# A change to a kernel

A Trainium2 kernel in raw Bass. Each change is traced through the code before it is run; then its result is given, and at the end why.

## The inputs

From the reference program:

~~~python
D_MODEL = 1024
BATCH = 1
SEQ = 2048
DEPTH = 1
DEC_BATCH = 8
DEC_SEQ = 8
PAST_LEN = 4096
PAGE_SIZE = 128
MIX_WIDTH = D_MODEL
ATT_HEADS = 8
ATT_KV_HEADS = 2
ATT_HEAD_DIM = 64
ATT_GROUP = ATT_HEADS // ATT_KV_HEADS
WINDOW = 128
ATT_BLOCK = WINDOW
ATT_SCALE = ATT_HEAD_DIM ** -0.5
ML_HEADS = 4
ML_V_DIM = 128
ML_QK_DIM = 64
ML_CHUNK = 64
ML_SCALE = ML_QK_DIM ** -0.5
D_FF = 2816
CONV_W = 3
EPS = 1e-6
ATT_Q_W = ATT_HEADS * ATT_HEAD_DIM
ATT_KV_W = ATT_KV_HEADS * ATT_HEAD_DIM
ML_QK_W = ML_HEADS * ML_QK_DIM
ML_V_W = ML_HEADS * ML_V_DIM
IN_WIDTH = ATT_Q_W + 2 * ATT_KV_W + 2 * ML_QK_W + 2 * ML_V_W + 2 * ML_HEADS
kernel_name = "hymba_swa_sink_mlstm_convffn_step"
_drawn_inputs = setup_inputs
def setup_inputs(seed: int = 0) -> dict:
    key = jax.random.key(seed)
    ks = jax.random.split(key, 24)
    f32 = jnp.float32
    nrm = lambda k, shape, s: jax.random.normal(k, shape, f32) * s
    b_gates = jnp.concatenate([
        nrm(ks[11], (DEPTH, ML_HEADS), 0.1),
        3.0 + nrm(ks[12], (DEPTH, ML_HEADS), 0.5)], axis=-1)
    return {
        "x_prompt": nrm(ks[0], (BATCH, SEQ, D_MODEL), 1.0),
        "x_sample": nrm(ks[1], (DEC_BATCH, DEC_SEQ, D_MODEL), 1.0),
        "cache_attn_k": nrm(ks[2], (DEPTH, DEC_BATCH, WINDOW, ATT_KV_HEADS, ATT_HEAD_DIM), 1.0),
        "cache_attn_v": nrm(ks[3], (DEPTH, DEC_BATCH, WINDOW, ATT_KV_HEADS, ATT_HEAD_DIM), 1.0),
        "state_mlstm_C": nrm(ks[4], (DEPTH, DEC_BATCH, ML_HEADS, ML_V_DIM, ML_QK_DIM), 0.1),
        "state_mlstm_n": nrm(ks[5], (DEPTH, DEC_BATCH, ML_HEADS, ML_QK_DIM), 0.1),
        "state_mlstm_m": nrm(ks[6], (DEPTH, DEC_BATCH, ML_HEADS), 1.0),
        "cache_ffn_conv": nrm(ks[7], (DEPTH, DEC_BATCH, CONV_W - 1, D_FF), 1.0),
        "norm_mix_w": 1.0 + nrm(ks[8], (DEPTH, D_MODEL), 0.02),
        "w_in": nrm(ks[9], (DEPTH, D_MODEL, IN_WIDTH), D_MODEL ** -0.5),
        "b_gates": b_gates,
        "q_norm_w": 1.0 + nrm(ks[13], (DEPTH, ATT_HEAD_DIM), 0.02),
        "k_norm_w": 1.0 + nrm(ks[14], (DEPTH, ATT_HEAD_DIM), 0.02),
        "sinks": nrm(ks[15], (DEPTH, ATT_HEADS), 0.5),
        "ml_norm_w": 1.0 + nrm(ks[16], (DEPTH, ML_V_W), 0.02),
        "w_out": nrm(ks[17], (DEPTH, MIX_WIDTH, D_MODEL), MIX_WIDTH ** -0.5),
        "norm_ffn_w": 1.0 + nrm(ks[18], (DEPTH, D_MODEL), 0.02),
        "w_ffn_in": nrm(ks[19], (DEPTH, D_MODEL, 2 * D_FF), D_MODEL ** -0.5),
        "conv_w": nrm(ks[20], (DEPTH, CONV_W, D_FF), CONV_W ** -0.5),
        "conv_b": nrm(ks[21], (DEPTH, D_FF), 0.02),
        "w_down": nrm(ks[22], (DEPTH, D_FF, D_MODEL), D_FF ** -0.5),
    }
def setup_inputs(seed=0):
    import zlib
    import numpy as np
    out = dict(_drawn_inputs(seed))
    spreads = {}
    factors = {'q_norm_w': 8.0,
     'k_norm_w': 2.9,
     'sinks': 64.0,
     'ml_norm_w': 6.984,
     'norm_ffn_w': 2.904,
     'conv_b': 5.636}
    for name, (base, spread) in spreads.items():
        noise = np.random.default_rng([zlib.crc32(name.encode()), seed]).standard_normal(out[name].shape)
        drawn = base * np.exp(spread * noise) if base else spread * noise
        out[name] = __import__('jax').numpy.asarray(drawn.astype(out[name].dtype))
    for name, factor in factors.items():
        out[name] = (out[name] * factor).astype(out[name].dtype)
    return out
~~~

## The kernel

This version passes the check below. Parts that the changes do not touch are left out, as marked.

~~~python
from contextlib import ExitStack
import concourse.bass as bass
from concourse import mybir
F32 = mybir.dt.float32
F32R = mybir.dt.float32r
ALU = mybir.AluOpType
ACT = mybir.ActivationFunctionType
AX = mybir.AxisListType.X
P = 128
D = 1024
KC = D // P
SEQ = 2048
NT = SEQ // P
SB, ST = 8, 8
NS = SB * ST
HQ, HKV, HD = 8, 2, 64
GQ = HQ // HKV
WIN = 128
MH, MQK, MV = 4, 64, 128
MVE = MV + 1
FF = 2816
FC = FF // P
CW = 3
# ... lines 24 to 27 left out
ATT_W = HQ * HD + 2 * HKV * HD
# ... lines 29 to 31 left out
MLQ = MH * MQK
MLV = MH * MV
ML_W = 2 * MLQ + 2 * MLV
GATES = 2 * MH
IN_W = ATT_W + ML_W + GATES
ML_G = 3
ML_GW = ML_W // ML_G
ML_SAMPLE_AT = 14
class Tile:
    def __init__(self, i, c):
        self.i, self.c, self.p = i, c, c % 2
    @property
    def n(self):
        return 2 * self.i + self.c
    @property
    def h(self):
        return self.i + self.c // 2
    def __add__(self, k):
        return Tile(self.i, self.c + k)
    def __sub__(self, k):
        return Tile(self.i, self.c - k)
def wait(eng, sem, value):
    if isinstance(value, int) and value <= 0:
        return
    eng.wait_ge(sem, value)
class Steps:
    def __init__(self, sem, per=1):
        self.sem, self.per = sem, per
    def mark(self, ins):
        ins.then_inc(self.sem, 1)
    def wait(self, eng, tile, step=None):
        step = self.per - 1 if step is None else step
        wait(eng, self.sem, self.per * tile.n + step + 1)
class Landed:
    def __init__(self, sems, per=1):
        self.sems, self.per = sems, per
    def mark(self, dma, tile):
        dma.then_inc(self.sems[tile.p], 16)
    def wait(self, eng, tile):
        wait(eng, self.sems[tile.p], 16 * self.per * (tile.h + 1))
def mm3(nc, out, a_hi, a_lo, b_hi, b_lo, first, last):
    nc.tensor.matmul(out, a_hi, b_hi, start=first, stop=False)
    nc.tensor.matmul(out, a_hi, b_lo, start=False, stop=False)
    return nc.tensor.matmul(out, a_lo, b_hi, start=False, stop=last)
# ... lines 76 to 85 stand in the diff
        at = (self.nc.sbuf_base + 31) // 32 * 32
        raw = self.sb(f"{name}_raw", shape)
        return raw, self.nc.alloc_sbuf_tensor_at(f"{self.tag}_{name}_lo", shape, F32R, offset=at)
    def sem(self, name):
        self.sems.append(self.nc.alloc_semaphore(name=f"{self.tag}_{name}"))
        return self.sems[-1]
    def steps(self, name, per=1):
        return Steps(self.sem(name), per)
    def landed(self, name, per=1):
        return Landed([self.sem(f"{name}0"), self.sem(f"{name}1")], per)
# ... lines 96 to 98 left out
class Weight:
    def __init__(self, keep, name, width, gates=0):
        self.width, self.main = width, width - gates
        at = (keep.nc.sbuf_base + 31) // 32 * 32
        self.offset = at
        raw = keep.sb(f"{name}_raw", [P, KC * width])
        self.raw = raw[:, :].rearrange("p (c n) -> p c n", c=KC)
        self.lo_buf = keep.nc.alloc_sbuf_tensor_at(f"{keep.tag}_{name}_lo", [P, KC * width], F32R, offset=at)
        self.lo = self.lo_buf[:, :].rearrange("p (c n) -> p c n", c=KC)
        self.landed = [keep.sem(f"{name}_landed{n}") for n in range(KC // 2)]
        self.gates_landed = keep.sem(f"{name}_gates_landed")
    def load(self, sp, src):
        for c in range(KC):
            sp.dma_start(self.raw[:, c, 0:self.main], src[c * P:(c + 1) * P, :]).then_inc(self.landed[c // 2], 16)
    def load_gates(self, sp, src):
        sp.dma_start(self.raw[:, :, self.main:self.width], src.rearrange("(c p) n -> p c n", p=P)).then_inc(self.gates_landed, 16)
    def use(self, k, name):
        self.hi_buf = k.sb(f"{name}_hi", [P, KC * self.width], F32R)
        self.hi = self.hi_buf[:, :].rearrange("p (c n) -> p c n", c=KC)
        self.sems(k, name)
    def use_over(self, k, offset):
# ... lines 120 to 122 left out
        self.sems(k, "next")
    def sems(self, k, name):
# ... lines 125 to 151 left out
class MlstmStart:
    POOL_CHUNKS, DVE_CHUNKS = (1, 4), (0, 2, 3, 5, 6, 7)
    def __init__(self, ahead, m_dram):
        self.w = Weight(ahead, "ml_w", ML_W)
        self.h_in = ahead.landed("ml_h_in")
        self.proj = ahead.steps("ml_proj", ML_G)
        self.z_ready = ahead.steps("ml_z_ready", ML_G)
        self.os = ahead.sb("os", [P, 4, HD])
        self.os_out = ahead.sem("os_out")
        self.gz = ahead.sb("gz", [P, 2, NT + 1, MH])
        self.m_dram = m_dram
    def use_over(self, k, w_offset, h_offset, x_offset):
        self.w.use_over(k, w_offset)
        self.h_offset, self.z_offset = h_offset, x_offset
        self.hh = k.nc.alloc_sbuf_tensor_at("att_next_hh", [P, 2, 2, D], F32R, offset=h_offset)
        self.z = k.nc.alloc_sbuf_tensor_at("att_next_z", [P, 2, ML_W], F32, offset=x_offset)
        self.cols_offset = x_offset + 2 * ML_W * 4
        self.cols = k.nc.alloc_sbuf_tensor_at("att_next_cols", [P, 5 * NT * MH], F32, offset=self.cols_offset)
        self.rows = k.nc.alloc_sbuf_tensor_at("att_next_rows", [P, 5 * P], F32, offset=self.cols_offset + 5 * NT * MH * 4)
    def load_h(self, sp, h_dram, t):
        self.h_in.mark(sp.dma_start(self.hh[:, t.p, :, :].bitcast(F32), h_dram[bass.ds(t.n, 1)].rearrange("a p b n -> (a p) b n")), t)
    def project_hi(self, nc, pe, bank, c):
        if c == 0:
            self.h_in.wait(pe, Tile(0, 0))
        pe.wait_ge(self.w.rounded, c + 1)
        at = slice(c * P, (c + 1) * P)
        for part in range(2):
            for g in range(ML_G):
                nc.tensor.matmul(bank[g][:, :], self.hh[:, 0, part, at], self.w.hi[:, c, g * ML_GW:(g + 1) * ML_GW],
                                 start=c == 0 and part == 0, stop=False)
    def project_lo(self, nc, pe, bank, c):
        at = slice(c * P, (c + 1) * P)
        if c in self.POOL_CHUNKS:
            pe.wait_ge(self.w.split_pool, self.POOL_CHUNKS.index(c) + 1)
        else:
            pe.wait_ge(self.w.split, self.DVE_CHUNKS.index(c) + 1)
        for g in range(ML_G):
            ins_ = nc.tensor.matmul(bank[g][:, :], self.hh[:, 0, 0, at], self.w.lo[:, c, g * ML_GW:(g + 1) * ML_GW],
                                    start=False, stop=c == KC - 1)
            if c == KC - 1:
                self.proj.mark(ins_)
    def keep_z(self, nc, act, bank, g):
        t = Tile(0, 0)
        self.proj.wait(act, t, g)
        self.z_ready.mark(nc.scalar.activation(self.z[:, 0, g * ML_GW:(g + 1) * ML_GW], bank[g][:, :], ACT.Copy))
def store_os(sp, o_dram, start):
# ... lines 198 to 205 left out
class Rooms:
    def __init__(self, nc, base):
        self.nc, self.base, self.end = nc, base, 0
# ... lines 209 to 215 left out
class OutStart:
    def __init__(self, nc, k, base):
        r = self.rooms = Rooms(nc, base)
        self.SET, self.T_SET = KC * 2 * P * 4, 3 * KH * P * 4
        self.A_BYTES = 7 * KH * HM * 4
        self.A_TAIL = self.A_BYTES - 7 * KH * GROUPS[0].H * 4
        self.at_b_hi0, self.at_t_hi0, self.at_small = r.room(self.SET), r.room(self.T_SET), r.room(832)
        self.at_w = r.room(2 * KC * D * 4 + 32)
        self.at_b1 = r.room(2 * self.SET + 2 * self.T_SET)
        self.at_a, self.at_a_hi = r.room(self.A_BYTES), r.room(self.A_BYTES)
        self.at_b0, self.at_t0 = r.room(self.SET), r.room(self.T_SET)
        chunks = lambda a: a[:, :].rearrange("p (c n) -> p c n", c=KC)
        self.w_raw, self.w_lo = (chunks(a) for a in r.twin("w", self.at_w, [P, KC * D]))
        self.w_hi = chunks(r.put("w_hi", self.at_w + KC * D * 4, [P, KC * D], F32R))
        self.o = r.put("o", self.at_a, [P, 2, D])
        self.x1 = r.put("x1", self.at_a_hi + self.A_BYTES - self.A_TAIL, [P, 2, D])
        self.norm_w = r.put("norm_w", self.at_b1, [P, D])
        self.o_hi = [r.put(f"o_hi{n}", self.at_b1 + (12 + 8 * n) * D, [P, D], F32R) for n in range(2)]
        self.o_lo = [r.put(f"o_lo{n}", self.at_b1 + (16 + 8 * n) * D, [P, D], F32R) for n in range(2)]
        self.w_landed = [k.sem(f"w_landed{n}") for n in range(KC // 2)]
        self.w_rounded, self.w_ready, self.norm_in = k.sem("w_rounded"), k.sem("w_ready"), k.sem("norm_in")
        self.o_in, self.x_in = k.landed("o_in"), k.landed("x_in")
        self.o_turned, self.o_rounded, self.o_split = k.steps("o_turned", 2), k.steps("o_rounded", 2), k.steps("o_split", 2)
        self.proj = k.steps("proj", 2)
        self.ml_o_out, self.state_out = k.landed("ml_o_out"), k.sem("state_out")
    def load_o(self, sp, p, o_dram):
        self.o_in.mark(sp.dma_start(self.o[0:p.rows, p.p, :], o_dram[p.row:p.row + p.rows, :]), p)
# ... lines 243 to 257 left out
    def turn_o(self, nc, pe, banks, ident):
        p = Position(0)
        self.o_in.wait(pe, p)
        for b in range(2):
            for c in range(4):
                ins_ = nc.tensor.transpose(banks[b][:, c * P:(c + 1) * P], self.o[:, 0, (b * 4 + c) * P:(b * 4 + c + 1) * P], ident[:, :])
# ... lines 264 to 284 left out
class Constants:
    def __init__(self, nc, C, ins, k):
        self.nc, self.C, self.ins = nc, C, ins
        self.built, self.landed, self.mix_in = k.sem("built"), k.sem("landed"), k.sem("mix_in")
        self.count = 0
    def load_mix(self, sp):
        sp.dma_start(self.C["norm_mix"][:, :], self.ins["norm_mix_w"][0:1, :].partition_broadcast(P)).then_inc(self.mix_in, 16)
    def load(self, sp):
        nc, C, ins, landed = self.nc, self.C, self.ins, self.landed
        for dst, src in (
            (C["q_norm"], ins["q_norm_w"][0:1, :].partition_broadcast(P)),
            (C["k_norm"], ins["k_norm_w"][0:1, :].partition_broadcast(P)),
            (C["ml_norm"], ins["ml_norm_w"][0:1, :].partition_broadcast(P)),
            (C["gate_bias"], ins["b_gates"][0:1, :].partition_broadcast(P)),
        ):
            sp.dma_start(dst[:, :], src).then_inc(landed, 16)
        for n in range(4):
            at = SLOT_HEAD[2 * n]
            sp.dma_start(C["sinks"][:, 2 * n:2 * n + 2], ins["sinks"][0:1, at:at + 2].partition_broadcast(P)).then_inc(landed, 16)
        with nc.allow_non_contiguous_dma(reason="a few gate biases and sinks"):
            sp.dma_start(C["sink_rows"][0:GQ, :], ins["sinks"][0, :].rearrange("(k j) -> j k", j=GQ)).then_inc(landed, 16)
        self.loads = 16 * 9
# ... lines 307 to 313 left out
    def build_first(self, pool):
        nc, C = self.nc, self.C
        self.done(nc.gpsimd.memset(C["ident"][:], 0.0))
        self.done(nc.gpsimd.memset(C["mhalf"][:], -0.5))
        self.select(pool, C["ident"][:, :], [[-1, P]], 0, 1, 1.0)
    FIRST = 3
    ALL = 26
    def build_rest(self, pool):
        nc, C = self.nc, self.C
# ... lines 323 to 337 left out
        self.select(pool, C["mask_s8"][:, :], [[-1, WIN + ST]], WIN, 1, NEG, op=ALU.is_ge)
        self.select(pool, C["blk"][:, :], [[-ST, SB]], 0, 1, 0.0, op=ALU.is_ge, in_=C["ones"][0:NS, 0:SB])
# ... lines 340 to 348 stand in the diff
        h_offset = (nc.sbuf_base + 31) // 32 * 32
        h_hi = k.sb("h_hi", [P, 2, D], F32R)
# ... lines 351 to 357 left out
        z = k.sb("z", [P, 2, ATT_W])
# ... lines 359 to 424 left out
        o_ready = k.steps("o_ready")
# ... lines 426 to 447 left out
        def h_bank(t, b):
# ... lines 449 to 455 stand in the diff
                x_normed.wait(sp, t - 2)
# ... lines 457 to 460 left out
            def store_h(t):
                h_split.wait(sp, t)
                cols = slice(0, D)
                if t.c == NT:
                    for part, src in ((0, h_hi), (1, h_lo)):
                        h_out.mark(sp.dma_start(h_dram[NT, :, part, :].rearrange("p (c r) -> p c r", c=KC)[:, :, 0:NS],
                                                src[:, t.p, :].bitcast(F32).rearrange("p (c r) -> p c r", c=KC)[:, :, 0:NS]), t)
                    return
                h_out.mark(sp.dma_start(h_dram[bass.ds(t.n, 1), :, 0, :].rearrange("a p n -> (a p) n"), h_hi[:, t.p, cols].bitcast(F32)), t)
                h_out.mark(sp.dma_start(h_dram[bass.ds(t.n, 1), :, 1, :].rearrange("a p n -> (a p) n"), h_lo[:, t.p, cols].bitcast(F32)), t)
            def store_o(t):
                o_ready.wait(sp, t)
                o_out.mark(sp.dma_start(o_dram[bass.ds(t.n * P, P), 0:QW], o[:, t.p, :]), t)
# ... lines 474 to 476 left out
            w.load(sp, ins["w_in"][0][:, 0:ATT_W])
            with nc.allow_non_contiguous_dma(reason="eight gate columns"):
                w.load_gates(sp, ins["w_in"][0][:, IN_W - GATES:IN_W])
            const.load(sp)
            def load_caches():
                sp.dma_start(ck[:, :, :], ins["cache_attn_k"][0].rearrange("b s k d -> s b (k d)")).then_inc(s_in, 16)
                sp.dma_start(cv[:, :, :], ins["cache_attn_v"][0].rearrange("b s k d -> s b (k d)")).then_inc(s_in, 16)
                for b_ in range(SB):
                    for cache, out in ((ins["cache_attn_k"], outs["k_sample"]), (ins["cache_attn_v"], outs["v_sample"])):
                        sp.dma_start(out[0, b_, 0:WIN - ST].rearrange("s k d -> s (k d)"),
                                     cache[0, b_, ST:WIN].rearrange("s k d -> s (k d)")).then_inc(s_out, 16)
            def period(t):
# ... lines 489 to 495 left out
                if static and t.c == 1:
                    load_ahead(sp)
# ... lines 498 to 503 left out
            start.load_h(sp, h_dram, Tile(0, 0))
            start.load_h(sp, h_dram, Tile(0, 1))
            z_ready.wait(sp, samp)
            for b_ in range(SB):
                sp.dma_start(vnew[:, b_, :], z[b_ * ST:(b_ + 1) * ST, samp.p, QW + KVW:ATT_W]).then_inc(s_vnew, 16)
            store_o(Tile(0, NT - 2))
            sp.wait_ge(g_dve, 15)
            sp.dma_start(start.m_dram.rearrange("t (h p) -> (t h) p", h=MH), g_neg).then_inc(g_out, 16)
            sp.dma_start(outs["m_prompt"][0], g_starts[:, GR:GR + MH]).then_inc(g_out, 16)
# ... lines 513 to 515 left out
            sp.dma_start(outs["v_prompt"][0, 0].rearrange("s k d -> s (k d)"), v[:, last.c % 3, :]).then_inc(v_out, 16)
            for b_ in range(SB):
                sp.dma_start(outs["v_sample"][0, b_, WIN - ST:WIN].rearrange("s k d -> s (k d)"),
                             z[b_ * ST:(b_ + 1) * ST, samp.p, QW + KVW:ATT_W]).then_inc(s_out, 16)
            qk_normed.wait(sp, samp)
            for b_ in range(SB):
                sp.dma_start(outs["k_sample"][0, b_, WIN - ST:WIN].rearrange("s k d -> s (k d)"),
# ... lines 523 to 531 left out
        @block.tensor
        def _(pe):
            def turn_h(t):
# ... lines 535 to 539 left out
                for b in range(2):
                    for c in range(4):
                        ins_ = nc.tensor.transpose(h_bank(t, b)[:, c * P:c * P + r],
                                                   hn[0:r, (b * 4 + c) * P:(b * 4 + c + 1) * P], C["ident"][0:r, 0:r])
# ... lines 544 to 563 left out
            def turn_p(t, first=False, banks=range(4)):
                s_exp.wait(pe, t, banks[0] // 2)
                for b in banks:
                    for hh in range(2):
                        h = 2 * b + hh
                        for part in ((1,) if first else (0, 1)):
                            at = hh * 256 + part * P
                            ins_ = nc.tensor.transpose(bank[4 + b][:, at:at + P],
                                                       s[:, h * 256 + part * P:h * 256 + (part + 1) * P], C["ident"][:, :])
# ... lines 573 to 577 left out
                    ins_ = nc.tensor.transpose(bank[2][:, j * P:j * P + r], qn[0:r, j * P:(j + 1) * P], C["ident"][0:r, 0:r])
                qk_turned.mark(ins_)
                qk_turned.mark(nc.tensor.transpose(bank[3][:, 0:r], kn[0:r, :], C["ident"][0:r, 0:r]))
# ... lines 581 to 634 left out
                ins_ = nc.tensor.transpose(bank[2][0:GR, n * P:(n + 1) * P], gz[:, n, 0:NT, :].rearrange("p t h -> p (t h)"), C["ident"][:, :])
# ... lines 636 to 642 left out
                    ins_ = nc.tensor.transpose(bank[b][:, c * P:(c + 1) * P], ck[:, b * 4 + c, :], C["ident"][:, :])
# ... lines 644 to 646 left out
            o_ready.wait(pe, last - 1)
            for j in range(GQ):
                ins_ = nc.tensor.transpose(bank[2][:, j * P:j * P + NS], qn[0:NS, j * P:(j + 1) * P], C["ident"][0:NS, 0:NS])
            qk_turned.mark(ins_)
            qk_turned.mark(nc.tensor.transpose(bank[3][:, 0:NS], kn_s[:, :], C["ident"][0:NS, 0:NS]))
# ... lines 652 to 672 left out
                ins_ = nc.tensor.transpose(bank[4][0:1, n * GR:(n + 1) * GR], src[:, P - 1:P], C["ident"][0:GR, 0:GR])
# ... lines 674 to 677 left out
            nc.tensor.transpose(bank[4][0:GR, 2 * GR:2 * GR + 1], g_starts[:, 0:GR], C["ident"][0:1, 0:1]).then_inc(g_pe, 1)
# ... lines 679 to 683 left out
                nc.tensor.transpose(bank[6][:, g * P:(g + 1) * P], ss[:, g, 0:WIN], C["ident"][:, :])
                ins_ = nc.tensor.transpose(bank[7][0:ST, g * P:(g + 1) * P], ss[:, g, WIN:WIN + ST], C["ident"][:, :])
# ... lines 686 to 691 left out
                nc.tensor.transpose(bank[5][:, n * GR:(n + 1) * GR], g_r[n], C["ident"][0:GR, 0:GR])
# ... lines 693 to 695 left out
            o_ready.wait(pe, last)
# ... lines 697 to 706 left out
        def _(act):
# ... lines 708 to 758 left out
            def period(t):
                static = isinstance(t.i, int)
                ahead = not (static and t.c + 2 > NT)
# ... lines 762 to 798 left out
        def _(dve):
# ... lines 800 to 908 left out
            def decays():
                dve.wait_ge(g_act, 3)
                nc.vector.tensor_scalar(g_diag, C["ident"][0:GR, 0:GR], g_r[1][:, P - 1:P], None, ALU.mult).then_inc(g_dve, 1)
# ... lines 912 to 934 left out
            def period(t):
                static = isinstance(t.i, int)
                ahead = not (static and t.c + 2 > NT)
                if ahead:
                    var_x(t + 2)
                if ahead:
# ... lines 941 to 945 left out
                if ahead:
# ... lines 947 to 1000 left out
        @block.gpsimd
        def _(pool):
            def rstd_x(t):
                r = rows(t)
                x_var.wait(pool, t)
                x_rstd.mark(nc.gpsimd.tensor_tensor(xr[0:r, :], xvar[0:r, :], C["mhalf"][0:r, 0:1], ALU.pow))
            def keep_v(t):
                r = rows(t)
                v_kept.mark(nc.gpsimd.tensor_tensor(v[0:r, t.c % 3, :], z[0:r, t.p, QW + KVW:ATT_W], C["ones"][0:r, 0:KVW], ALU.mult))
# ... lines 1010 to 1014 left out
            def rstd_z(t):
                r = rows(t)
                z_var.wait(pool, t)
                z_rstd.mark(nc.gpsimd.tensor_tensor(qr[0:r, :], qvar[0:r, :], C["mhalf"][0:r, :], ALU.pow))
# ... lines 1019 to 1037 left out
            def period(t):
# ... lines 1039 to 1044 left out
                if static and t.c == NT - 1:
                    qk_turned.wait(pool, t)
                    pool.dma_start(outs["k_prompt"][0, 0].rearrange("s k d -> s (k d)"), kn[:, :]).then_inc(k_out, 16)
# ... lines 1048 to 1059 stand in the diff
        k.sb("w_rest", [P, (start.h_offset - w.hi_offset) // 4 - KC * w.width])
        assert (nc.sbuf_base + 31) // 32 * 32 == start.h_offset
        k.sb("hh", [P, 2, 2, D], F32R)
        assert (nc.sbuf_base + 31) // 32 * 32 == start.z_offset
        k.sb("z", [P, 2, ML_W])
# ... lines 1065 to 1078 left out
        CT = k.sb("CT", [P, 2, MVE])
# ... lines 1080 to 1107 left out
        h_done = k.steps("h_done")
# ... lines 1109 to 1115 left out
        o_ready = k.steps("o_ready")
        o_out = first.ml_o_out
        state_zero = k.sem("state_zero")
        prompt_turned, prompt_kept = k.sem("prompt_turned"), k.sem("prompt_kept")
# ... lines 1120 to 1144 left out
        R = k.sb("rows", [MH, 4, NS])
# ... lines 1146 to 1157 left out
        Cp = k.sb("Cp", [P, 2 * P])
# ... lines 1159 to 1162 left out
            ins_.then_inc(ev[name], 1)
        DELTA = (6, 4, 2, 3)
# ... lines 1165 to 1171 stand in the diff
                if n >= 2:
                    capped.wait(sp, Tile(0, n - 2))
                sp.dma_start(neg_m[:, n % 2, :], start.m_dram[n:n + 1, :].partition_broadcast(P)).then_inc(m_in[n % 2], 16)
            def load_h(t):
                proj.wait(sp, t - 2)
                dst = hh[:, t.p, :, :].bitcast(F32)
                if is_sample(t):
                    cut = lambda x_: x_.rearrange("p a (c r) -> p (a c) r", r=P)[:, :, 0:NS]
                    h_in.mark(sp.dma_start(cut(dst), cut(h_dram[NT])), t)
                else:
                    n = token_tile(t)
                    h_in.mark(sp.dma_start(dst, h_dram[n:n + 1].rearrange("a p b n -> (a p) b n")), t)
            def store_o(t):
                o_ready.wait(sp, t)
                r, at = rows(t), token_tile(t) * P
                o_out.mark(sp.dma_start(o_dram[at:at + r, QW:QW + MLV], o[0:r, t.p, :]), t)
# ... lines 1188 to 1193 left out
            store_os(sp, o_dram, start)
            def store_sample_state():
                sp.wait_ge(ev["mscan"], SB)
                with nc.allow_non_contiguous_dma(reason="32 stabilisers"):
                    sp.dma_start(outs["m_sample"][0].rearrange("b h -> h b"),
                                 m_s[:, :].rearrange("h (b t) -> h b t", t=ST)[:, :, ST - 1]).then_inc(ev["out"], 16)
                sp.wait_ge(ev["nn"], 2)
                sp.dma_start(outs["n_sample"][0].rearrange("b h d -> b (h d)"), nn[:, :]).then_inc(ev["out"], 16)
                for hd in range(MH):
                    sp.wait_ge(ev["Cn"], hd + 1)
                    sp.dma_start(outs["C_sample"][0, :, hd].rearrange("b v d -> v b d"), Cn[:, hd]).then_inc(ev["out"], 16)
            def load_out_start():
# ... lines 1206 to 1208 left out
                first.load_o(sp, Position(0), o_dram)
                first.load_w(sp, ins)
                first.load_o(sp, Position(1), o_dram)
# ... lines 1212 to 1230 left out
        @block.tensor
        def _(pe):
# ... lines 1233 to 1243 left out
            def turn(t):
                r = rows(t)
                state.wait(pe, t - 1)
                for n in range(4):
                    ins_ = nc.tensor.transpose(bank[2][:, n * P:n * P + r], z[0:r, t.p, QM + n * P:QM + (n + 1) * P], C["ident"][0:r, 0:r])
                turned.mark(ins_)
            def scores(t):
# ... lines 1251 to 1256 left out
                for j in range(2):
                    for n in range(2):
                        part, at = slice(n * MQK, (n + 1) * MQK), slice(j * P, (j + 1) * P)
                        ins_ = nc.tensor.matmul(bank[(4, 7)[n]][:, j * MVE:(j + 1) * MVE], q_T[part, at], CT[part, j, :], start=True, stop=True)
# ... lines 1261 to 1272 left out
            def turn_gates():
                inter_kept.wait(pe, samp - 1)
                for n in range(2):
                    ins_ = nc.tensor.transpose(bank[4][0:MH, n * NS:(n + 1) * NS], gz[0:NS, n, NT, :], C["ident"][0:NS, 0:NS])
                sig(ins_, "gates_turned")
            def turn_states(q):
                for n in range(4):
                    b_, j = (4 * q + n) // 2, (4 * q + n) % 2
                    ins_ = nc.tensor.transpose(bank[5 + q % 2][:, n * P:(n + 1) * P],
                                               C0[:, b_ * MH + 2 * j:b_ * MH + 2 * j + 2, :].rearrange("v h d -> v (h d)"), C["ident"][:, :])
                sig(ins_, "C0_turned")
            def turn_normalisers():
                for j in range(2):
                    ins_ = nc.tensor.transpose(bank[7][:, j * SB:(j + 1) * SB], n0[:, j * P:(j + 1) * P], C["ident"][0:SB, 0:SB])
# ... lines 1287 to 1302 left out
                    nc.tensor.transpose(bank[7][0:NS, n * MH:(n + 1) * MH], R[:, n, :], C["ident"][0:MH, 0:MH])
# ... lines 1304 to 1306 left out
                sig(nc.tensor.transpose(bank[7][0:SB, 16 + MH * SB:16 + MH * SB + MH], sc, C["ident"][0:MH, 0:MH]), "spread")
# ... lines 1308 to 1332 left out
                    ins_ = nc.tensor.transpose(bank[5][0:NS, hd * P:(hd + 1) * P], iT[:, hd, :], C["ident"][:, :])
# ... lines 1334 to 1345 left out
                    ins_ = nc.tensor.transpose(bank[4][:, j * P:(j + 1) * P], CT[:, j, 0:MV], C["ident"][:, :])
# ... lines 1347 to 1393 left out
        def _(act):
# ... lines 1395 to 1418 left out
            def keep_inter(t):
                inter.wait(act, t)
                h_done.wait(act, t - 1)
# ... lines 1422 to 1445 left out
            def keep_num_s():
                h_done.wait(act, samp - 1)
# ... lines 1448 to 1493 left out
            nc.scalar.activation(Cp[:, :], bank[4][:, 0:2 * P], ACT.Copy).then_inc(prompt_kept, 1)
        @block.vector
        def _(dve):
# ... lines 1497 to 1542 left out
            def gate_out(t):
                r = rows(t)
                o_exp.wait(dve, t)
                o_ready.wait(dve, t - 1)
# ... lines 1547 to 1717 left out
        @block.gpsimd
        def _(pool):
# ... lines 1720 to 1733 left out
            def square_h(t):
                r = rows(t)
                o_ready.wait(pool, t - 1)
                h_done.wait(pool, t)
                h_square.mark(nc.gpsimd.tensor_tensor(hq[0:r, :], h[0:r, :], h[0:r, :], ALU.mult))
            def rstd_h(t):
# ... lines 1740 to 1742 left out
                h_rstd.mark(nc.gpsimd.tensor_tensor(hr[0:r, :], hvar[0:r, :], C["mhalf"][0:r, 0:MH], ALU.pow))
# ... lines 1744 to 1747 left out
            def period(t):
                keep_v(t)
                weigh_k(t)
                square_h(t)
                rstd_h(t)
                weigh_h(t)
            pool.wait_ge(state_zero, 1)
            tiles_each(period, 0, NT + 1)
        return Cp, CT
class Position(Tile):
    def __init__(self, n):
        super().__init__(0, n)
    def __add__(self, k):
        return Position(self.c + k)
# ... lines 1762 to 1784 left out
class Group:
    def __init__(self, index, base, prompt, samples, item):
        self.index, self.base, self.pn, self.sample = index, base, prompt, samples > 0
        self.TG = prompt + samples
        self.H = self.TG // 2
        self.ntile = (self.TG + P - 1) // P
        self.items = [(j, g) for j in range(self.ntile) for g in range(2)]
        self.NI = len(self.items)
        self.item = item
        self.ahead = 6 if self.sample else 4
# ... lines 1795 to 1798 left out
NP = FC // 2
# ... lines 1800 to 1806 left out
B11, B21, B22, T1, T2, T3, T4 = range(7)
PRODUCTS = ((A11, B11, 0), (S2, T2, 1), (A12, B21, 0), (S3, T3, 1), (S1, T1, 2), (A22, T4, 1), (S4, B22, 2))
# ... lines 1809 to 1815 stand in the diff
    TG = max(G.TG for G in groups)
    ntile = max(G.ntile for G in groups)
    HEAD = CW - 1
# ... lines 1819 to 1826 left out
    conv_rows = put("conv_rows", at_a_hi, [SB * (CW - 1) + CW + 1, FF])
# ... lines 1828 to 1850 left out
    conv_s = acc[:, ntile - 1, 0:FC * NSC]
    rows_s = acc[:, ntile - 1, FC * NSC:FC * NSC + 3 * P]
    rows_p = b_raw[1][0:FC * HEAD, 0:P]
# ... lines 1854 to 1899 left out
    s_dram = h2_dram[:, 1].rearrange("p c n -> p (c n)")
# ... lines 1901 to 1954 left out
    def kept_parts(p, b):
# ... lines 1956 to 1959 left out
        for half in range(2):
            lo, hi = max(at_, half * G.H), min(end_, (half + 1) * G.H)
            if lo < hi:
# ... lines 1963 to 1969 stand in the diff
            o_turned.wait(sp, p - 2)
            first.load_o(sp, p, o_dram)
# ... lines 1972 to 1974 left out
        def store_x1(p):
            x_normed.wait(sp, p)
            x1_out.mark(sp.dma_start(x1_dram[p.tile, 0:p.rows, :], x1[0:p.rows, p.p, :]), p)
        def store_h(p):
            h_kept.wait(sp, p)
            n = slice(KH * p.paired, KC)
            sp.dma_start(h2_dram[:, 0, n, p.row:p.row + P], h_of(p)[:, :].rearrange("p (c r) -> p c r", r=P)[:, n, :]).then_inc(h_out, 16)
# ... lines 1982 to 1987 left out
        def store_y(G, j):
            w_added(sp, (G, NP - 1), 2 * j + 1)
            if G.tile(j) == NT:
                sp.dma_start(outs["y_sample"].rearrange("b t d -> (b t) d"), acc[0:NS, j, :]).then_inc(y_out[j], 16)
            else:
                sp.dma_start(outs["y_prompt"][0, G.base + j * P:G.base + (j + 1) * P, :], acc[:, j, :]).then_inc(y_out[j], 16)
        def load_acc(G, j):
# ... lines 1995 to 1997 left out
            sp.dma_start(acc[0:r, j, :], x1_dram[G.tile(j), 0:r, :]).then_inc(acc_in[j], 16)
# ... lines 1999 to 2014 left out
        def load_next_a(G):
            last = (groups[G.index - 1], NP - 1)
            free = (6, 9, 10, 12, 13, 13, 13) if G.index == 1 else range(7, 14)
            for slot in A_ORDER:
                w_prod(sp, last, free[slot])
                if slot in (A11, A12, A22):
                    part, col = slot != A11, G.base + G.H * (slot == A22)
                    src = h2_dram[:, 0, part * KH:(part + 1) * KH, col:col + G.H]
# ... lines 2023 to 2025 left out
        def store_conv_s():
            sp.wait_ge(rows_kept, 2)
            dst = outs["conv_sample"][0].rearrange("b c (f k) -> f (b c) k", k=P)
            for q in range(3):
                n = min(8, FC - 8 * q)
                sp.dma_start(dst[8 * q:8 * q + n], rows_s[0:n * NSC, q * P:(q + 1) * P]).then_inc(rows_out, 16)
        load_o(positions[2])
        Cp, CT = prompt_state
        for j in range(2):
            for hd in range(2):
                sp.dma_start(outs["C_prompt"][0, 0, 2 * j + hd], Cp[:, j * P + hd * MQK:j * P + (hd + 1) * MQK]).then_inc(first.state_out, 16)
                with nc.allow_non_contiguous_dma(reason="a normaliser of 64"):
                    sp.dma_start(outs["n_prompt"][0, 0, 2 * j + hd, :].rearrange("(d a) -> d a", a=1),
                                 CT[hd * MQK:(hd + 1) * MQK, j, MV:MVE]).then_inc(first.state_out, 16)
        sp.wait_ge(first.state_out, 16 * 8)
        first.ml_o_out.wait(sp, Tile(0, NT))
        first.ml_o_out.wait(sp, Tile(0, NT - 1))
        sp.dma_start(conv_rows[0:SB * (CW - 1), :], ins["cache_ffn_conv"][0].rearrange("b c f -> (b c) f")).then_inc(rows_in, 16)
        sp.dma_start(conv_rows[SB * (CW - 1):SB * (CW - 1) + CW, :], ins["conv_w"][0]).then_inc(rows_in, 16)
        sp.dma_start(conv_rows[SB * (CW - 1) + CW:SB * (CW - 1) + CW + 1, :], ins["conv_b"][0:1, :]).then_inc(rows_in, 16)
        for p in positions:
            if p.c >= 1:
                store_x1(p - 1)
                if 2 <= p.c + 1 <= LAST_AT:
                    load_x(p + 1)
                if (p - 2).paired:
                    store_s(p - 2)
            if 1 <= p.c <= LAST_AT - 2:
                load_o(p + 2)
            if p.c == SAMPLE_AT + 1:
                load_b(0, 0)
            if p is final:
# ... lines 2058 to 2101 left out
        sp.dma_start(outs["conv_prompt"][0, 0].rearrange("c (f k) -> f c k", k=P), rows_p).then_inc(rows_out, 16)
# ... lines 2103 to 2107 left out
    @block.tensor
    def _(pe):
        def turn_o(p):
            o_in.wait(pe, p)
            for b in range(2):
                o_split.wait(pe, p - 1, b)
                for c in range(4):
                    ins_ = nc.tensor.transpose(bank[2 + b][:, c * P:c * P + p.rows],
                                               o[0:p.rows, p.p, (b * 4 + c) * P:(b * 4 + c + 1) * P], ident[0:p.rows, 0:p.rows])
                o_turned.mark(ins_)
        def turn_h(p):
            x_normed.wait(pe, p)
            for b in range(2):
                h_kept.wait(pe, p - 1, b)
                for c in range(4):
                    ins_ = nc.tensor.transpose(bank[4 + b][:, c * P:c * P + p.rows],
                                               hn[0:p.rows, (b * 4 + c) * P:(b * 4 + c + 1) * P], ident[0:p.rows, 0:p.rows])
# ... lines 2125 to 2133 left out
        def turn_rows():
            pe.wait_ge(rows_in, 48)
            n = SB * (CW - 1) + CW + 1
            for f in range(FC):
                ins_ = nc.tensor.transpose(bank[6][:, f * n:(f + 1) * n], conv_rows[:, f * P:(f + 1) * P], ident[0:n, 0:n])
# ... lines 2139 to 2197 left out
        def turn_conv_p():
            w_tail(pe, LAST, 0)
            pe.wait_ge(rows_kept, 2)
            nc.tensor.transpose(bank[3][0:FC * HEAD, 0:P], halo[:, :], ident[:, :]).then_inc(rows_turned, 1)
# ... lines 2202 to 2227 left out
    def _(act):
# ... lines 2229 to 2305 left out
        def keep_conv_s():
            act.wait_ge(rows_turned, 1)
            nc.scalar.activation(rows_s[:, 0:2 * P], bank[3][:, 0:2 * P], ACT.Copy).then_inc(rows_kept, 1)
            n = FC * NSC - 2 * P
            nc.scalar.activation(rows_s[0:n, 2 * P:3 * P], bank[3][0:n, 2 * P:3 * P], ACT.Copy).then_inc(rows_kept, 1)
        def keep_conv_p():
            act.wait_ge(rows_turned, 2)
            nc.scalar.activation(rows_p, bank[3][0:FC * HEAD, 0:P], ACT.Copy).then_inc(rows_kept, 1)
# ... lines 2314 to 2354 left out
                round_d(r, 1)
        for p in positions:
            if p is not final:
                round_o(p + 1)
            if p.c == 1:
                act.wait_ge(first.state_out, 16 * 8)
                first.ml_o_out.wait(act, Tile(0, NT))
                first.ml_o_out.wait(act, Tile(0, NT - 1))
            if p is final:
                w_s_made(act, final.pair - 1, 3)
# ... lines 2365 to 2385 left out
    @block.vector
    def _(dve):
# ... lines 2388 to 2525 left out
        for p in positions:
            add_x(p, 0)
            if p.c == 3:
                dve.wait_ge(rows_laid, 1)
                nc.vector.tensor_copy(conv_cols[:, :], bank[6][:, 0:FC * CC]).then_inc(cols_laid, 1)
# ... lines 2531 to 2549 left out
        for q in range(3):
            for n in range(max(G.ahead, 4 * q), 4 * q + 4):
# ... lines 2552 to 2556 left out
    @block.gpsimd
    def _(pool):
        def rstd_x(p):
            x_normed.wait(pool, p - 1)
            x_var.wait(pool, p)
            x_rstd.mark(nc.gpsimd.tensor_tensor(xr[0:p.rows, :], xvar[0:p.rows, :], mhalf[0:p.rows, 0:1], ALU.pow))
# ... lines 2563 to 2604 left out
        def heads(r):
            G, i = r
            w_made(pool, before(r), 1)
            nc.gpsimd.tensor_copy(cc[:, :, :], conv_cols[:, 2 * i * CC:2 * (i + 1) * CC].rearrange("p (x c) -> p x c", x=2)).then_inc(cols_kept, 1)
            if G.index == 0:
                ins_ = nc.gpsimd.memset(gp[:, :, 0:HEAD], 0.0)
            else:
                ins_ = nc.gpsimd.tensor_copy(gp[:, :, 0:HEAD], halo[:, 2 * i * HEAD:2 * (i + 1) * HEAD].rearrange("p (x c) -> p x c", x=2))
# ... lines 2613 to 2616 left out
        def tails(r):
# ... lines 2618 to 2625 left out
            nc.gpsimd.tensor_copy(halo[:, 2 * i * HEAD:2 * (i + 1) * HEAD].rearrange("p (x c) -> p x c", x=2),
# ... lines 2627 to 2655 left out
def constant_buffers(nc, ctx):
    def sb(name, shape):
        return ctx.enter_context(nc.sbuf_tensor(name, shape, F32))
    names = {
        "mask": [P, 4 * P], "cap": [P, P], "cap64": [NS, NS], "sel_head": [MH, MH * P], "sel_t": [ST, P],
        "sel_j": [GQ, P], "mask_s8": [ST, WIN + ST], "blk": [NS, SB], "ones": [P, P],
        "norm_mix": [P, D], "ml_norm": [P, MLV], "q_norm": [P, HD], "k_norm": [P, HD],
# ... lines 2663 to 2668 stand in the diff
        def kept(name, shape):
            return outer.enter_context(nc.sbuf_tensor(name, shape, F32))
# ... lines 2671 to 2698 stand in the diff
_OUTS = [("y_prompt", (1, SEQ, D)), ("y_sample", (SB, ST, D)),
         ("k_prompt", (1, 1, WIN, HKV, HD)), ("v_prompt", (1, 1, WIN, HKV, HD)),
         ("C_prompt", (1, 1, MH, MV, MQK)), ("n_prompt", (1, 1, MH, MQK)), ("m_prompt", (1, 1, MH)),
         ("conv_prompt", (1, 1, CW - 1, FF)),
         ("k_sample", (1, SB, WIN, HKV, HD)), ("v_sample", (1, SB, WIN, HKV, HD)),
         ("C_sample", (1, SB, MH, MV, MQK)), ("n_sample", (1, SB, MH, MQK)), ("m_sample", (1, SB, MH)),
         ("conv_sample", (1, SB, CW - 1, FF))]
def kernel(**inputs):
# ... lines 2707 to 2712 left out
    for name in _INS:
        a = _np.ascontiguousarray(inputs[name])
        arrays[f"in_{name}_dram"] = a
        args.append(nc.dram_tensor(f"in_{name}_dram", a.shape, _mybir.dt.from_np(a.dtype), kind="ExternalInput").ap())
    for name, shape in _OUTS:
        results.append(nc.dram_tensor(f"out_{name}_dram", shape, F32, kind="ExternalOutput").ap())
    h_dram = nc.dram_tensor("h_parts", (NT + 1, P, 2, D), F32, kind="Internal").ap()
    o_dram = nc.dram_tensor("mixed", (SEQ + NS, D), F32, kind="Internal").ap()
    x1_dram = nc.dram_tensor("x1", (NT + 1, P, D), F32, kind="Internal").ap()
    h2_dram = nc.dram_tensor("h2_parts", (P, 2, KC, SEQ + NS), F32, kind="Internal").ap()
    trunk_step(nc, dict(zip(_INS, args)), {n: r for (n, _), r in zip(_OUTS, results)}, h_dram, o_dram, x1_dram, h2_dram)
    r = _run(nc, [arrays], core_ids=[0])
    return tuple(r.results[0][f"out_{name}_dram"] for name, _ in _OUTS)
~~~

## The check

Each version is built for the chip and then run in the instruction-level simulator with its race detector on. The run must end, and the outputs must be finite and agree with the reference within bounds. A version can fail by a data race, a semaphore race, a deadlock, NaN or inf, wrong values, a read of memory that it has not written, or a refusal by the build. The simulator fills memory that was never written with NaN and refuses most reads of bytes that still belong to an earlier tile. The race detector takes semaphore waits and drains, with what follows from them, as order. Queue order serves between TensorE's matmuls and transposes, except in the row-tile case below; on another engine it does not order a compute instruction's write after an earlier compute instruction's read, whatever the distance. It also counts as data races, when nothing orders them, two engines on one PSUM bank and 32-partition quadrant, reads included; two matmuls from different row tiles of one tiling mode into one bank and quadrant; and two Pool instructions in which different Q7 cores both read or both write the same 16 partitions, the cores being counted from each operand's start partition. A wait on an engine's compute instruction covers its earlier compute instructions. Most reads of SBUF or PSUM bytes last written under another tensor's name are refused, padding included.

## Change 1, to the kernel above

~~~diff
--- before.py
+++ after.py
@@ -76,10 +76,6 @@
 class Stage:
     def __init__(self, nc, ctx, tag):
         self.nc, self.ctx, self.tag, self.sems = nc, ctx, tag, []
-        ctx.callback(self.clear)
-    def clear(self):
-        self.nc.clear_and_free_semaphores(self.sems)
-        self.nc.all_engine_barrier()
     def sb(self, name, shape, dt=F32):
         return self.ctx.enter_context(self.nc.sbuf_tensor(f"{self.tag}_{name}", shape, dt))
     def twin(self, name, shape):
@@ -340,9 +336,9 @@
         self.select(pool, C["blk"][:, :], [[ST, SB]], ST - 1, -1, 0.0, op=ALU.is_ge)
         assert self.count == self.ALL
         pool.wait_ge(self.built, self.ALL)
-def attention(nc, C, bank, ins, outs, h_dram, o_dram, w, start, load_ahead):
+def attention(nc, block, k, C, bank, ins, outs, h_dram, o_dram, w, start, load_ahead):
     with ExitStack() as ctx:
-        k = Stage(nc, ctx, "att")
+        k.ctx = ctx
         const = Constants(nc, C, ins, k)
         next_w = start.w
         w.use(k, "w")
@@ -449,7 +445,6 @@
             if b == 0:
                 return bank[2]
             return bank[4] if isinstance(t.i, int) and t.i == 0 and t.c == 1 else bank[0]
-        block = ctx.enter_context(nc.Block())
         @block.sync
         def _(sp):
             def load_x(t):
@@ -1048,12 +1043,12 @@
                 weigh_qk(t + 1)
             tiles_each(period, 0, NT)
             next_w.subtract_pool(nc, pool, start.POOL_CHUNKS)
-def mlstm(nc, C, bank, ins, outs, h_dram, o_dram, start, first):
+def mlstm(nc, block, k, C, bank, ins, outs, h_dram, o_dram, start, first):
     QM, KM, VM, OM = 0, MLQ, 2 * MLQ, 2 * MLQ + MLV
     G, GW = ML_G, ML_GW
     slot = [(h % 2) * 2 + h // 2 for h in range(MH)]
     with ExitStack() as ctx:
-        k = Stage(nc, ctx, "ml")
+        k.ctx = ctx
         w = start.w
         assert (nc.sbuf_base + 31) // 32 * 32 == w.hi_offset
         k.sb("w_hi", [P, KC * w.width])
@@ -1165,7 +1160,6 @@
         def nq_of(hd):
             bk, at = ((7, 64), (4, 2 * P))[hd % 2]
             return bank[bk][0:NS, at + (hd // 2) * SB:at + (hd // 2 + 1) * SB]
-        block = ctx.enter_context(nc.Block())
         @block.sync
         def _(sp):
             def load_m(n):
@@ -1809,7 +1803,7 @@
 PIECE_OF = (0, 1, 0, 2, 3, 2, 3)
 A_ORDER = (A11, S2, A12, S3, S1, A22, S4)
 A_SUMS = ((S1, S3, A22, ALU.add), (S2, S1, A11, ALU.subtract), (S3, A11, S3, ALU.subtract), (S4, A12, S2, ALU.subtract))
-def late(nc, k, ctx, first, bank, ident, mhalf, ins, outs, o_dram, x1_dram, h2_dram, conv_cols, halo, prompt_state):
+def late(nc, block, k, first, bank, ident, mhalf, ins, outs, o_dram, x1_dram, h2_dram, conv_cols, halo, prompt_state):
     CC = SB * (CW - 1) + CW + 1
     NSC = SB * (CW - 1)
     groups = GROUPS
@@ -1963,7 +1957,6 @@
                 slot = ((A11, A12), (S3, A22))[half][b]
                 parts.append((A_raw(slot, G)[:, :, lo - half * G.H:hi - half * G.H], lo - at_, hi - at_))
         return parts
-    block = ctx.enter_context(nc.Block())
     @block.sync
     def _(sp):
         def load_o(p):
@@ -2663,6 +2656,9 @@
         "sinks": [P, HQ], "gate_bias": [P, GATES], "sink_rows": [GQ, HKV],
     }
     return {n: sb(n, shape) for n, shape in names.items()}
+def end_stages(nc, stages):
+    nc.clear_and_free_semaphores([sem for stage in stages for sem in stage.sems])
+    nc.all_engine_barrier()
 def trunk_step(nc, ins, outs, h_dram, o_dram, x1_dram, h2_dram):
     rows = SB * (CW - 1)
     with ExitStack() as outer:
@@ -2671,28 +2667,34 @@
         ident = kept("ident", [P, P])
         mhalf = kept("mhalf", [P, HQ + HKV])
         bank = [outer.enter_context(nc.psum_tensor(f"bank{b}", [P, 512], F32)) for b in range(8)]
-        late_stage = Stage(nc, outer, "late")
+        stages = [Stage(nc, outer, tag) for tag in ("ahead", "first", "att", "ml", "late")]
+        ahead, att_start, att_stage, ml_stage, late_stage = stages
         sizes = [4 * FC * (rows + CW + 1), 4 * FC * (CW - 1), 0]
         base = nc.sbuf_base
         for size in sizes:
             base = (base + 31) // 32 * 32 + size
         first = OutStart(nc, late_stage, base)
-        with ExitStack() as inner:
-            C = constant_buffers(nc, inner)
-            C["ident"], C["mhalf"] = ident, mhalf
-            ahead = Stage(nc, inner, "ahead")
-            m_dram = nc.dram_tensor("gate_rows", (NT, MH * P), F32, kind="Internal").ap()
-            start = MlstmStart(ahead, m_dram)
-            w_in = ins["w_in"][0]
-            def load_ml_w(sp):
-                start.w.load(sp, w_in[:, ATT_W:ATT_W + ML_W])
-            with ExitStack() as first_ctx:
-                att_w = Weight(Stage(nc, first_ctx, "first"), "att_w", ATT_W + GATES, GATES)
-                attention(nc, C, bank, ins, outs, h_dram, o_dram, att_w, start, load_ml_w)
-            prompt_state = mlstm(nc, C, bank, ins, outs, h_dram, o_dram, start, first)
-        conv_cols = kept("conv_cols", [P, FC * (rows + CW + 1)])
-        halo = kept("halo", [P, FC * (CW - 1)])
-        late(nc, late_stage, outer, first, bank, ident, mhalf, ins, outs, o_dram, x1_dram, h2_dram, conv_cols, halo, prompt_state)
+        inner = outer.enter_context(ExitStack())
+        C = constant_buffers(nc, inner)
+        C["ident"], C["mhalf"] = ident, mhalf
+        ahead.ctx = inner
+        m_dram = nc.dram_tensor("gate_rows", (NT, MH * P), F32, kind="Internal").ap()
+        start = MlstmStart(ahead, m_dram)
+        w_in = ins["w_in"][0]
+        def load_ml_w(sp):
+            start.w.load(sp, w_in[:, ATT_W:ATT_W + ML_W])
+        with ExitStack() as first_ctx, nc.Block() as block:
+            att_start.ctx = first_ctx
+            att_w = Weight(att_start, "att_w", ATT_W + GATES, GATES)
+            attention(nc, block, att_stage, C, bank, ins, outs, h_dram, o_dram, att_w, start, load_ml_w)
+        end_stages(nc, (att_start, att_stage))
+        with nc.Block() as block:
+            prompt_state = mlstm(nc, block, ml_stage, C, bank, ins, outs, h_dram, o_dram, start, first)
+            inner.close()
+            conv_cols = kept("conv_cols", [P, FC * (rows + CW + 1)])
+            halo = kept("halo", [P, FC * (CW - 1)])
+            late(nc, block, late_stage, first, bank, ident, mhalf, ins, outs, o_dram, x1_dram, h2_dram, conv_cols, halo, prompt_state)
+        end_stages(nc, (ahead, ml_stage, late_stage))
 _INS = ["x_prompt", "x_sample", "cache_attn_k", "cache_attn_v", "state_mlstm_C", "state_mlstm_n", "state_mlstm_m",
         "cache_ffn_conv", "norm_mix_w", "w_in", "b_gates", "q_norm_w", "k_norm_w", "sinks", "ml_norm_w", "w_out",
         "norm_ffn_w", "w_ffn_in", "conv_w", "conv_b", "w_down"]
~~~

### Trace

1. Hunks in order.
   - `Stage` loses its exit callback and `clear`, so each clear and its barrier leave the stage.
   - `attention` takes `block` and `k` and sets `k.ctx = ctx`. Its own `nc.Block()` goes.
   - `mlstm` gets the same change; `late` takes `block`, loses its `ctx` argument, and its own `nc.Block()` goes.
   - `end_stages` clears the semaphores of several stages and then runs one barrier.
   - `trunk_step` makes five stages, gives attention one block, and gives mlstm and late one shared block. `inner.close()` stands between those two.
   - No tensor shape, PSUM bank index, wait value or engine instruction changes inside the three bodies.

2. Is `Stage.ctx` right when buffers are made? `ahead.ctx = inner` precedes `MlstmStart(ahead, m_dram)`, and `att_start.ctx = first_ctx` precedes `Weight(att_start, ...)`. `k.ctx = ctx` is the first statement inside the `with` of attention and of mlstm. `late_stage` keeps `outer`, and `OutStart` was already built with it. Every `k.sb` therefore enters a live stack. The tags are still "ahead", "first", "att", "ml" and "late", so names stay distinct.

3. Are addresses kept? `inner` is opened where the `with` stood, so the constants start at the same `sbuf_base`. `first_ctx` closes when the attention block ends, as before. `ctx` closes as mlstm returns, and `inner.close()` then precedes `kept("conv_cols", ...)`. The base seen by `conv_cols` is the old one, as `OutStart` assumed with sizes 4*22*20 = 1760, 4*22*2 = 176 and 0. `inner` is also registered on `outer`, and closing an emptied stack again does nothing. Space does not grow.

4. Attention's end. The block exits, then `end_stages(nc, (att_start, att_stage))` clears both lists and runs a barrier. Formerly the att list and then the first list were cleared, each with a barrier, and no engine work stood between them. The ahead semaphores, such as `ml_h_in`, stay live in both versions. mlstm starts after that barrier, so this boundary keeps its order.

5. Semaphore values between mlstm and late. The ml list was formerly cleared before late, and now it stays allocated until the end. Late-stage semaphores such as `o_turned` and `ml_o_out` were never cleared between the two, so their counts (16 per landed DMA) agree as before. Does the number still fit? The ahead, ml and late lists are now alive together at late's allocation. The complete lists are left out, so no total can be formed and no overflow is shown.

6. The removed boundary. Each engine now runs from mlstm into late with no block end between. PE keeps queue order. Sync, Activation, Vector and Pool need semaphore order for each overlay of mlstm memory.

7. Sync's first work in late is `load_o(positions[2])`, which waits `o_turned` for position 0: 2*0+1+1 = 2. It writes slot 0 of `o`, which position 0's transposes read, so that wait closes it. Slot 0 already belonged to `first.o` in mlstm, since `first.load_o(sp, Position(0), o_dram)` stands in mlstm.

8. Next, Sync reads `Cp` and `CT`. `Cp` is written by Activation's last mlstm instruction, `nc.scalar.activation(Cp[:, :], bank[4][:, 0:2 * P], ACT.Copy).then_inc(prompt_kept, 1)`. Does Sync wait on it? Nothing between `load_o(positions[2])` and the DMA names `prompt_kept`, and late does not receive that semaphore. Its consumer must lie inside mlstm, and the end of mlstm's Sync body is left out. The wait for position 0's `o_turned` orders this read only if PE took `prompt_kept` before those transposes. This is the sharpest open place, and the printed lines do not settle it. `CT` is at least finished before PE's `prompt_turned` transposes.

9. Overwriting `Cp`, `CT` and the last `o` tiles. Sync waits `first.state_out` at 16*8 = 128, which is four C stores plus four n stores. It then takes both `ml_o_out` parities before loading `conv_rows` at `at_a_hi`. Activation takes the same three waits at `p.c == 1`. The full DMA counts mean the stores' reads of those buffers have ended. Those stores waited `o_ready`, so Vector's and Pool's tile work behind them is ordered too.

10. Constants overlaid. `mask` comes first with 2048 bytes, and `conv_cols` and `halo` end near 1952, so both lie over `mask`. `conv_cols` is written at `p.c == 3` after `rows_laid`. That chain starts at Sync's `rows_in` DMAs, which follow step 9's waits. `b_hi0` (8192 bytes) covers the selectors, `ones` and part of `norm_mix`. Its filling starts from `load_b(0, 0)` at `SAMPLE_AT + 1`, many positions later.

11. Weight area. `ml_w_raw` is 8*1536*4 = 49152 bytes, and `at_small` falls inside it. Its last readers in mlstm are PE projections. What late writes there waits for PE's output projection, issued later on the same queue. `o_hi` and `o_lo` lie over `w_hi`, also read only by PE, and their rounding waits on PE's turn of that position.

12. PSUM. Late's `turn_h` writes bank 4 while Activation may still copy bank 4 into `Cp`. `turn_h(0)` first takes `x_normed`, which rests on position 0's projection and statistics. Activation's `round_o(1)` follows the `Cp` copy in its queue. Whether `x_normed(0)` covers that copy depends on omitted lines. `turn_o(1)` uses banks 2 and 3 and waits `o_split` of position 0.

13. Shared block. `@block.sync` and its siblings are now applied twice to one block. The two bodies must be appended per engine, and the printed lines show no rule against it. The final `end_stages` follows the block exit and clears ahead, ml and late, whose increments mlstm and late await as before.

14. Weighing. No wait is visibly broken, and the overlays met first were already driven by semaphores of `first`, which bridge both bodies. The riskiest new access is Sync's read of `Cp`. The line that should close it is the consumer of `prompt_kept` in mlstm. If that consumer guards neither Sync nor PE's turn, a data race on `Cp` comes first. The forecast leans to a pass, with a data race as the main alternative.

Verdict before the run: it passes the check (chance of passing: 56 in 100).

### Result

The version failed with a data race.

~~~text
RaceCondition: Single-core race (core 0)
READ(ml_Cp) without proper synchronization with prior op WRITE(ml_Cp) which is Activation instruction #519, but this READ is only synchronized with Activation instructions through #518. The current op is SDMA packets on HWDGE queue of SP (qSPDynamicHW) engines 0,1,2,3,4,5,6,7,8,9,10,11,12,13,14,15 (#244 on engine 0).
Prior Instruction I-6581 : ACT Activation wait:S[ml_prompt_turned]>=1 out=[dt.float32@ml_Cp_set:[[256, 128], [1, 256]]] in=[dt.float32@bank4_set:[[512, 128], [1, 256]], 0, 1, 0] func=ActivationFunctionType.Copy  update:S[ml_prompt_kept]++1
Current Instruction I-7708 :  SP DMACopy out=[dt.float32@out_C_prompt_dram_set:[[64, 128], [1, 64]]] in=[dt.float32@ml_Cp_set:[[256, 128], [1, 64]]] queue=qSPDynamicHW mode=Copy oob_is_err=True cce_op=AluOpType.bypass single_packet=False ant_dge_precooked=True  update:S[late_state_out]+=16
~~~

## Trying a fix

Step 8 found it: `ml_prompt_kept` marks Activation #519, the write of `ml_Cp`; the C store's read of `ml_Cp`, Sync's I-7708, is ordered only through #518. Step 12's bank 4 is the open question on PE. Both consumers need that semaphore, which `mlstm` can return.

~~~diff
--- before.py
+++ after.py
@@ -1748,5 +1748,5 @@
             pool.wait_ge(state_zero, 1)
             tiles_each(period, 0, NT + 1)
-        return Cp, CT
+        return Cp, CT, prompt_kept
 class Position(Tile):
     def __init__(self, n):
@@ -2024,5 +2024,6 @@
                 sp.dma_start(dst[8 * q:8 * q + n], rows_s[0:n * NSC, q * P:(q + 1) * P]).then_inc(rows_out, 16)
         load_o(positions[2])
-        Cp, CT = prompt_state
+        Cp, CT, prompt_kept = prompt_state
+        sp.wait_ge(prompt_kept, 1)
         for j in range(2):
             for hd in range(2):
@@ -2101,4 +2102,5 @@
     @block.tensor
     def _(pe):
+        pe.wait_ge(prompt_state[2], 1)
         def turn_o(p):
             o_in.wait(pe, p)
~~~

Sync now waits for the copy itself, and through it for PE's turns of `CT`. PE takes the same wait before its late writes to PSUM. Activation needs only PE's earlier `prompt_turned`, so no cycle appears, and no semaphore or buffer is added. A second printed increment of `prompt_kept` is absent. The main risk is another overlay behind the removed boundary, such as late work by Vector or Pool, which the first race hid. Chance of passing: 64 in 100.

The patched version passed the check.

The run confirms that the waits close the reported race and that no further fault shows in the simulator; the patched version was not run on a chip. Sync's wait cures the fault. "Both consumers need that semaphore" is a guess for PE: the message names only the `Cp` read, and step 12 left bank 4 to omitted lines. PE's wait, untested alone, may be more order than needed and holds late's PE work behind the copy.

## Why change 1 failed

The Trainium skill's big-picture page gives the rule: engines run independently and are ordered only by semaphores. Its DMA page adds that DMA engines wait on none themselves, so the issuing engine must. Before the change, the end of mlstm's own block and the `all_engine_barrier()` in `Stage.clear` protected this read. A chip is exposed too: the DMA may send bytes of `Cp` not yet written. No run shown measures how often it would.

The trace in hindsight. Step 8 reached the exact pair and found that "Nothing between `load_o(positions[2])` and the DMA names `prompt_kept`". Step 14 then went wrong: "No wait is visibly broken", and a lean to a pass. It leaned on a consumer of `prompt_kept` in mlstm that guards Sync or PE's turn, though no printed line showed one. Step 8's "Its consumer must lie inside mlstm" was already unfounded: with the block end and barrier behind it, the old kernel needed no such wait for this store.

The printed code pointed the other way. The printed store of `Cp` stands in late, and the diff removed the block end and barrier before it without adding a wait. The ends of mlstm's Sync and PE bodies are left out, so the print alone could not exclude an older wait there; the message settles that none gave this order. Step 14's reason that semaphores of `first` bridge both bodies does not reach `Cp`: `o_turned` counts PE transposes, and `state_out` is raised by the reading DMAs themselves.

Step 12's open question on bank 4 is not named by the message. The patched version adds a PE wait that closes it. The pass shows no remaining fault at the other handovers in the simulator. The recounts of 2, 128, 1760, 176, 8192 and 49152 hold.

To carry over. When a change merges two blocks and drops the barrier between them, list every buffer the first body hands to the second, and every buffer or PSUM bank of the first that the second overwrites. For each, look for what orders the later access after the earlier one: a wait, a drain, a chain that follows from them, or queue order where that counts. A handover left with no such order decides the forecast; where the lines that could hold it are left out, it should weigh heavily toward a race.
